# A change to a kernel

A Trainium2 kernel in raw Bass. Each change is traced through the code before it is run; then its result is given, and at the end why.

## The inputs

From the reference program:

~~~python
D_MODEL = 1024
BATCH = 1
SEQ = 256
DEPTH = 1
DEC_BATCH = 8
DEC_SEQ = 4
PAST_LEN = 2048
PAGE_SIZE = 128
LRU_WIDTH = D_MODEL
LRU_HEADS = 16
LRU_HEAD_DIM = LRU_WIDTH // LRU_HEADS
CONV_WIDTH = 4
LRU_C = 8.0
POOL_WIDTH = D_MODEL
POOL_WINDOWS = (2, 4, 8, 16)
POOL_GROUPS = len(POOL_WINDOWS)
POOL_GROUP_DIM = POOL_WIDTH // POOL_GROUPS
POOL_BUF = max(POOL_WINDOWS) - 1
N_EXPERTS = 32
TOP_K = 4
D_EXPERT = D_MODEL
SWIGLU_LIMIT = 7.0
SWIGLU_ALPHA = 1.702
PLE_DIM = 256
EPS = 1e-6
IN_COLS = LRU_WIDTH + POOL_WIDTH + 2 * D_MODEL
kernel_name = "hybrid_rglru_pool_moe_decode_step"
~~~

The reference program's inputs, by name, type and shape:

~~~text
x_prompt: float32 [1, 256, 1024]
x_sample: float32 [8, 4, 1024]
p_prompt: float32 [1, 1, 256, 256]
p_sample: float32 [1, 8, 4, 256]
state_lru_h: float32 [1, 8, 1024]
state_conv: float32 [1, 8, 3, 1024]
state_pool: float32 [1, 8, 15, 1024]
g_mix: float32 [1, 1024]
w_in: float32 [1, 1024, 4096]
conv_w: float32 [1, 4, 1024]
conv_b: float32 [1, 1024]
w_rg_a: float32 [1, 16, 64, 64]
b_rg_a: float32 [1, 1024]
w_rg_x: float32 [1, 16, 64, 64]
b_rg_x: float32 [1, 1024]
lru_lambda: float32 [1, 1024]
pool_w: float32 [1, 4, 256, 256]
pool_scale: float32 [1, 1024]
w_proj_a: float32 [1, 1024, 1024]
w_proj_b: float32 [1, 1024, 1024]
w_out: float32 [1, 1024, 1024]
g_moe: float32 [1, 1024]
w_router: float32 [1, 1024, 32]
b_router: float32 [1, 32]
w_gate_up: float32 [1, 32, 1024, 2048]
b_gate_up: float32 [1, 32, 2048]
w_down: float32 [1, 32, 1024, 1024]
b_down: float32 [1, 32, 1024]
g_ple: float32 [1, 1024]
w_ple_gate: float32 [1, 1024, 1024]
w_ple: float32 [1, 256, 1024]
g_ple_post: float32 [1, 1024]
g_final: float32 [1024]
~~~

## The kernel

This version passes the check below. Parts that the changes do not touch are left out, as marked.

~~~python
from contextlib import ExitStack
import concourse.bass as bass
from concourse import mybir
ALU = mybir.AluOpType
ACT = mybir.ActivationFunctionType
AX = mybir.AxisListType
F32 = mybir.dt.float32
BF16 = mybir.dt.bfloat16
I32 = mybir.dt.int32
U32 = mybir.dt.uint32
P = 128
D = 1024
KC = D // P
SEQ = 256
DB, DS = 8, 4
NTOK = SEQ + DB * DS
TT = 3
ROWS = [128, 128, 32]
TAIL = 48
CONV = 4
PB = 15
PG = 4
WIN = [2, 4, 8, 16]
HIST = DB * (PB + 1 + CONV - 1)
PLE = 256
EPS = 1e-6
NE = 32
TOPK = 4
CAP = 64
PASSES = -(-NTOK // CAP)
NCH = NE * PASSES
LIMIT, ALPHA = 7.0, 1.702
XA_W = (CONV - 1) + SEQ + DB * (CONV - 1 + DS)
XC_W = XA_W - (CONV - 1)
XB_W = PB + SEQ + DB * (PB + DS)
SLOTS = 6
FRONT = [("in", 0, 0), ("in", 2, 1), ("in", 1, 2), ("in", 3, 3), ("in", 4, 4), ("in", 5, 5),
         ("in", 6, 0), ("in", 7, 1), ("b", 0, 2), ("b", 1, 3), ("a", 0, 4), ("a", 1, 5),
         ("out", 0, 0), ("out", 1, 1)]
MOE_SLOT = [2, 3, 4, 5, 0, 1]
CHUNK_BANK = {"gate": 0, "hT": 0, "xT": 1, "up": 1, "x": 2, "out": 2}
B_S, B_Y = 3, [4, 5, 6]
PAIRS = NE // 2
GATE_LOADS, SMALL_LOADS = 4, 3
GU_PIECES, PIECES = KC // 2, KC // 2 + 2
BIAS_PARTS = 3
BIAS_ROWS = BIAS_PARTS * NE
V_GMIX, V_CW, V_CB, V_BRA, V_BRX, V_LAM, V_PS, V_GMOE, V_GPLE = 0, 8, 40, 48, 56, 64, 72, 80, 88
NVEC = 96
def front_pieces():
    uses, turn = [0] * SLOTS, {}
    for w, j, s in FRONT:
        turn[(w, j)] = (s, uses[s])
        uses[s] += 1
    return turn
def z_order():
    out = []
    for p in range(4):
        out += [2 * p, 2 * p + 1, 8 + 2 * p, 9 + 2 * p]
    return out + list(range(16, 32))
def plan_psum():
    turns, uses = {}, [0] * 8
    ring, at = [0, 1, 2, 7], [0]
    def take(name, bank=None):
        if bank is None:
            bank = ring[at[0] % 4]
            at[0] += 1
        turns[name] = (bank, uses[bank])
        uses[bank] += 1
    for c in range(KC - 1):
        take(("uT", c), [0, 1, 2, 7, 3, 4, 5][c])
    take("vec0", 6)
    take("rstd", 6)
    take(("uT", KC - 1), 0)
    take("vec1", 6)
    at[0] = 1
    order = z_order()
    for n, c in enumerate(order):
        take(("z", c))
        if n == 1:
            for i in range(3):
                take(("hist", i), 4 + i)
        if n % 4 == 3 and n < 16:
            for i in range(4):
                take(("gate", n // 4, i), 3 + i)
        if n % 4 == 1 and 4 < n < 20:
            for e in range(2):
                take(("pool", n // 4 - 1, e))
    for w, states in (("b", [0, 1]), ("a", [2])):
        for i in states:
            for h in range(2):
                take(("state", i, h))
        if w == "a":
            for t in range(TT):
                take(("pT", t))
        for c in range(KC):
            take((w, c))
    for t in range(TT):
        for half in range(2):
            take(("out", half, t))
        for h in range(2):
            if t:
                take(("xT", t - 1, h))
    take("logits")
    for h in range(2):
        take(("xT", TT - 1, h))
    take(("ple", 0, 0), 3)
    take(("ple", 0, 1), 4)
    take("rank")
    for i, name in enumerate([("ple", 2, 0), ("ple", 2, 1), ("ple", 1, 0), ("ple", 1, 1)]):
        take(name, 5 + i if i < 2 else 3 + i - 2)
    return turns, uses
def plan_tail():
    names = []
    for kind in ("x2T", "pg"):
        names += [(kind, t, h) for t in range(TT) for h in range(2)]
    return {name: (n % 8, n // 8) for n, name in enumerate(names)}
def chunk_turn(kind, n):
    turn = {"gate": 0, "hT": 1, "xT": 0, "up": 1, "x": -1, "out": 2}[kind]
    return CHUNK_BANK[kind], (max(0, 2 * n + turn) if isinstance(n, int) else n * 2 + turn)
def last_product(w, j):
    if w == "in":
        return ("z", [c for c in z_order() if c // 4 == j][-1])
    return ("out", j, TT - 1) if w == "out" else (w, 4 * j + 3)
def hybrid_layer(nc, x_prompt, x_sample, p_prompt, p_sample, state_lru_h, state_conv, state_pool,
                 g_mix, w_in, conv_w, conv_b, w_rg_a, b_rg_a, w_rg_x, b_rg_x, lru_lambda,
                 pool_w, pool_scale, w_proj_a, w_proj_b, w_out, g_moe, w_router, b_router,
                 w_gate_up, b_gate_up, w_down, b_down, g_ple, w_ple_gate, w_ple, g_ple_post, g_final,
                 y_prompt, y_sample, h_prompt, conv_prompt, pool_prompt, h_sample, conv_sample, pool_sample):
    piece_turn = front_pieces()
    turns, bank_uses = plan_psum()
    ctx = ExitStack()
    with ctx:
        def sb(name, shape, dt=F32):
            return ctx.enter_context(nc.sbuf_tensor(name, shape, dt))
        def sem(name):
            return ctx.enter_context(nc.semaphore(name))
        ps = ctx.enter_context(nc.psum_tensor("ps", [P, 8, 512], F32))
        ring = sb("ring", [P, SLOTS, KC, 512])
        x_tok = sb("x_tok", [P, TT, D])
        u_tok = sb("u_tok", [P, TT, D])
# ... lines 142 to 144 left out
        before = sb("before", [P, P], BF16)
# ... lines 146 to 149 left out
        gate_x = sb("gate_x", [P, KC, P])
        poolw = sb("poolw", [P, PG, 2, 256])
        wrouter = sb("wrouter", [P, KC, NE])
        brouter = sb("brouter", [P, NE])
# ... lines 154 to 158 left out
        hist_pool, hist_h, hist_conv = (hist[:, :, a:b] for a, b in
                                        ((0, DB * PB), (DB * PB, P), (P, HIST)))
        tail_a = sb("tail_a", [P, KC, TAIL])
        tail_b = sb("tail_b", [P, KC, TAIL])
        xa = sb("xa", [P, 2, 2 * XA_W])
        mixed = sb("mixed", [P, 2, NTOK])
        inv_count = sb("inv_count", [P, PB])
# ... lines 166 to 175 left out
        comb = sb("comb", [P, TT, NE])
        pick_d = sb("pick_d", [P, CAP], BF16)
        pick_gu = sb("pick_gu", [P, CAP], BF16)
        slot = sb("slot", [P, TT, NCH + 1])
        passes_f = sb("passes_f", [P, 4])
        passes_i = sb("passes_i", [P, 1], I32)
        flat_u = u_tok[:].rearrange("p t d -> p (t d)")
        flat_x = x_tok[:].rearrange("p t d -> p (t d)")
        xc, r_, i_, a_ = (flat_u[:, k * 2 * XC_W:(k + 1) * 2 * XC_W].rearrange("p (c w) -> p c w", c=2)
                          for k in range(4))
        xb, s1, s2 = (flat_x[:, k * 2 * XB_W:(k + 1) * 2 * XB_W].rearrange("p (c w) -> p c w", c=2)
                      for k in range(3))
        raw_hist = work[:, 3, 0:D]
        raw_conv = work[:, 3, D:2 * D]
        raw_vec = work[:, 4, 0:P]
        flat_w = work[:].rearrange("p a b -> p (a b)")
        state_z = flat_w[:, 0:2 * D].rearrange("p (i d) -> p i d", i=2)
        at = KC * NTOK
        bias = flat_w[:, at:at + 3 * D]
        at += 3 * D
        state_h = flat_w[:, at:at + D]
        bias_parts = flat_w[:, at:at + 3 * D // 2].bitcast(BF16)
        at += 3 * D // 2
        g_last = flat_w[:, at:at + D]
        ple = flat_w[:, 5 * KC * NTOK - TT * D:5 * KC * NTOK].rearrange("p (t d) -> p t d", t=TT)
        g_post = gate_x[:].rearrange("p c w -> p (c w)")
        p_tok = gate_a[:].rearrange("p c w -> p (c w)")[:, 0:TT * PLE].rearrange("p (t c) -> p t c", t=TT)
        wple = poolw[:].rearrange("p a b c -> p (a b c)").rearrange("p (k c) -> p k c", k=2)
        pT = mixed
        rstd_row = mixed[:, 0, :]
        square_row = xa[:].rearrange("p a b -> p (a b)")[:, 0:D]
        xg = flat_w[:, 0:KC * CAP].rearrange("p (c s) -> p c s", c=KC)
        gate = flat_w[:, 512:1024]
        up = flat_w[:, 1024:1536]
        sg = flat_w[:, 1536:2048]
        sel = flat_w[:, 2048:2048 + TT * CAP].rearrange("p (t s) -> p t s", s=CAP)
        hT = gate_a[:].rearrange("p c w -> p (c w)")[:, 0:KC * CAP].rearrange("p (c s) -> p c s", s=CAP)
        x_rows = gate_a[:].rearrange("p c w -> p (c w)")[:, 512:1024]
        used = poolw[:].rearrange("p a b c -> p (a b c)")
# ... lines 215 to 246 left out
        h_scanned = sem("h_scanned")
        ya_ready = sem("ya_ready")
        mixed_ready = sem("mixed_ready")
        merged_ready = sem("merged_ready")
        x_back = sem("x_back")
        state_stored = sem("state_stored")
        top_ready = sem("top_ready")
        member_ready = sem("member_ready")
# ... lines 255 to 260 left out
        hidden_ready = sem("hidden_ready")
        bias_cast = sem("bias_cast")
        bias_rest = sem("bias_rest")
        bias_landed = sem("bias_landed")
        t_landed = sem("tail_weights_landed")
        p_landed = sem("p_landed")
# ... lines 267 to 284 left out
        stat_set = sem("stat_set")
# ... lines 286 to 288 left out
        def tok(t):
            return slice(t * P, t * P + ROWS[t])
        def prompt_samples(buf, pad):
            return buf[:, pad:pad + SEQ], \
                buf[:, pad + SEQ:pad + SEQ + DB * (pad + DS)].rearrange("p (b w) -> p b w", b=DB)
        def quarter(q):
            rows = ring[:, MOE_SLOT[q // 2], :, :].rearrange("p a b -> p (a b)").rearrange("p (k c) -> p k c", k=4)
            return rows[:, 2 * (q % 2):2 * (q % 2) + 2, :]
        def whole_piece(q):
            return ring[:, MOE_SLOT[q], :, :].rearrange("p a b -> p (a b)")
        def column_half(name):
            t, half = (name[2], name[1]) if name[0] == "out" else (name[1], name[2])
            at = ROWS[t] * half if t == TT - 1 else 0
            return slice(at, at + ROWS[t])
        def wait_filled(eng, name):
            bank, turn = turns[name]
            eng.wait_ge(filled[bank], turn + 1)
            return bank
        def wait_read(eng, name):
            bank, turn = turns[name]
            eng.wait_ge(emptied[bank], turn + 1)
        def begin_chunk(eng, kind, n):
            bank, turn = chunk_turn(kind, n)
            eng.wait_ge(emptied[bank], turn + bank_uses[bank])
            return bank
        def chunk_filled(eng, kind, n):
            bank, turn = chunk_turn(kind, n)
            eng.wait_ge(filled[bank], turn + (bank_uses[bank] + 1))
            return bank
        def chunk_read(eng, kind, n):
            bank, turn = chunk_turn(kind, n)
            eng.wait_ge(emptied[bank], turn + (bank_uses[bank] + 1))
        def pair_bank(i):
            return B_Y[i % 3], i // 3
        tail_turns = plan_tail()
        def wait_tail_filled(eng, name):
            bank, turn = tail_turns[name]
            eng.wait_ge(t_filled[bank], turn + 1)
            return bank
        def wait_tail_read(eng, name):
            bank, turn = tail_turns[name]
            eng.wait_ge(t_emptied[bank], turn + 1)
        class Chain:
            def __init__(self, eng, s):
                self.eng, self.s, self.n = eng, s, 0
            def __call__(self, ins):
                ins.then_inc(self.s, 1)
                self.n += 1
                return self.n
            def need(self, n):
                self.eng.wait_ge(self.s, n)
            def link(self, ins):
                self.need(self(ins))
        FRONT_IN = {"in": w_in[0], "a": w_proj_a[0], "b": w_proj_b[0], "out": w_out[0]}
# ... lines 343 to 345 left out
        def load_vectors(eng, part):
            for at, v in shares[part]:
                rows = v.rearrange("a (c p) -> (a c) p", p=P) if v is not conv_w \
                    else v.rearrange("a k (c p) -> (a k c) p", p=P)
                eng.dma_start(raw_vec[at:at + rows.shape[0], :], rows).then_inc(vec_landed[part], 16)
        block = ctx.enter_context(nc.Block())
        @block.sync
        def _(sp):
            def piece(dst_slot, src):
                return sp.dma_start(ring[:, dst_slot, :, :], src.rearrange("(k p) c -> p k c", p=P))
            def front_piece_used(w, j):
                bank, turn = turns[last_product(w, j)]
                sp.wait_ge(filled[bank], turn + 1)
# ... lines 359 to 361 left out
            def half_piece(k0):
                rows = FRONT_IN["in"][P * k0:P * k0 + 4 * P, 0:512].rearrange("(k p) c -> p k c", p=P)
                return sp.dma_start(ring[:, FRONT[0][2], k0:k0 + 4, :], rows)
            half_piece(0).then_inc(first_landed, 16)
            half_piece(4).then_inc(landed[FRONT[0][2]], 16)
            holder = {FRONT[0][2]: FRONT[0][:2]}
            for w, j, s in FRONT[1:]:
# ... lines 369 to 385 left out
            def piece_used(q, n):
                if q == GU_PIECES - 1 or q == PIECES - 1:
                    chunk_filled(sp, "up" if q < GU_PIECES else "out", n - 1)
                else:
                    sp.wait_ge(piece_used_up[q], n)
            def expert_piece(q, e):
                if q < GU_PIECES:
                    src = gu_rows[bass.ds(e * D + 2 * P * q, 2 * P), :].rearrange("(p k) c -> p (k c)", k=2)
                else:
                    src = dn_rows[bass.ds(e * D + 4 * P * (q - GU_PIECES), 4 * P), :] \
                        .rearrange("(p k) c -> p (k c)", k=4)
                sp.dma_start(whole_piece(q), src).then_inc(piece_landed[q], 16)
# ... lines 398 to 416 left out
            for t in range(TT):
                sp.wait_ge(y_ready, t + 1)
                dst = y_prompt[0, P * t:P * t + P, :] if t < 2 else y_sample.rearrange("b t d -> (b t) d")
                sp.dma_start(dst, y_tok[0:ROWS[t], t, :]).then_inc(y_stored, 16)
            sp.wait_ge(y_stored, 16 * TT)
        @block.gpsimd
        def _(pool):
# ... lines 424 to 435 left out
            load_vectors(pool, 1)
            pool.wait_ge(landed[FRONT[0][2]], 16)
            for dst, src in ((raw_hist[0:DB * PB, :], state_pool[0].rearrange("b t d -> (b t) d")),
                             (raw_hist[DB * PB:P, :], state_lru_h[0]),
                             (raw_conv[0:DB * (CONV - 1), :], state_conv[0].rearrange("b t d -> (b t) d"))):
                pool.dma_start(dst, src).then_inc(hist_landed, 16)
            pool.wait_ge(mixed_ready, PG)
            pool.dma_start(pool_sample[0, :, 0:PB - DS, :], state_pool[0, :, DS:PB, :]).then_inc(state_stored, 16)
            pool.wait_ge(x_cleared, 1)
            for t in range(2):
                pool.dma_start(x_tok[:, t, :], x_prompt[0, P * t:P * t + P, :]).then_inc(x_back, 16)
            pool.dma_start(x_tok[0:32, 2, :], x_sample.rearrange("b t d -> (b t) d")).then_inc(x_back, 16)
            wait_filled(pool, ("gate", 3, 3))
            wait_filled(pool, ("pool", 3, 1))
            for t in range(2):
                pool.dma_start(p_tok[:, t, :], p_prompt[0, 0, P * t:P * t + P, :]).then_inc(p_landed, 16)
            pool.dma_start(p_tok[0:32, 2, :], p_sample[0].rearrange("b t d -> (b t) d")).then_inc(p_landed, 16)
            pool.dma_start(wple, w_ple[0].rearrange("(k p) c -> p k c", p=P)).then_inc(p_landed, 16)
            pool.dma_start(gain_pairs[:].rearrange("p (j k) -> p j k", k=2),
                           g_moe[0].rearrange("(j p k) -> p j k", p=P, k=2)).then_inc(gain_landed, 16)
            pool.dma_start(g_post, g_ple_post[0:1, :].partition_broadcast(P)).then_inc(g_post_landed, 16)
            for i in range(3):
                for h in range(2):
                    wait_read(pool, ("state", i, h))
            stores = [
                (conv_prompt[0, 0], state_z[13:16, 0, :]),
                (pool_prompt[0, 0], state_z[1:16, 1, :]),
                (h_prompt[0], state_h[15:16, :]),
            ]
            for b in range(DB):
                at = 16 + DS * b
                stores += [(conv_sample[0, b], state_z[at + 1:at + DS, 0, :]),
                           (pool_sample[0, b, PB - DS:PB, :], state_z[at:at + DS, 1, :]),
                           (h_sample[0, b:b + 1, :], state_h[at + DS - 1:at + DS, :])]
            for dst, src in stores:
                pool.dma_start(dst, src).then_inc(state_stored, 16)
            pool.wait_ge(state_stored, 16 * (len(stores) + 1))
            wait_filled(pool, ("a", KC - 1))
            for i in range(BIAS_PARTS):
                pool.dma_start(bias[NE * i:NE * i + NE, 0:2 * D], b_gate_up[0]).then_inc(bias_landed, 16)
                pool.dma_start(bias[NE * i:NE * i + NE, 2 * D:3 * D], b_down[0]).then_inc(bias_landed, 16)
            for half in range(2):
                wait_filled(pool, ("out", half, TT - 1))
            pool.dma_start(g_last, g_final.rearrange("(a d) -> a d", a=1).partition_broadcast(P)) \
                .then_inc(g_last_landed, 16)
            pool.wait_ge(g_last_landed, 16)
            pool.wait_ge(g_post_landed, 16)
            pool.wait_ge(gain_landed, 16)
            pool.wait_ge(p_landed, 16 * 4)
        @block.tensor
        def _(pe):
            def begin(name):
                bank, turn = turns[name]
                if turn:
                    pe.wait_ge(emptied[bank], turn)
                return bank
            def turn_block(bank, col, src, rows, width=P):
                return pe.transpose(ps[0:width, bank, col:col + rows], src, ident[0:rows, 0:rows])
            def product(name, pairs, out, ready=None):
                b = begin(name)
                for k, (lhs, rhs) in enumerate(pairs):
                    if ready is not None:
                        pe.wait_ge(ready, k + 1)
                    mm = pe.matmul(out(b), lhs, rhs, start=(k == 0), stop=(k == len(pairs) - 1))
                mm.then_inc(filled[b], 1)
            def wait_piece(w, j):
                s, turn = piece_turn[(w, j)]
                pe.wait_ge(landed[s], 16 * (turn + 1))
                return s
            def channel_block(name, s, c, rhs):
                col = (c % 4) * P
                if name == ("z", z_order()[0]):
                    b = begin(name)
                    for k in range(KC):
                        if k % 4 == 0:
                            pe.wait_ge(first_landed, 16) if k == 0 else pe.wait_ge(landed[s], 16)
                        wait_read(pe, ("uT", k))
                        mm = pe.matmul(ps[:, b, 0:NTOK], ring[:, s, k, col:col + P], rhs[:, k, :],
# ... lines 514 to 516 left out
                product(name, [(ring[:, s, k, col:col + P], rhs[:, k, :]) for k in range(KC)],
                        lambda b: ps[:, b, 0:NTOK])
            def column_products(kind, t, rows, weights):
                names = [("out", h, t) if kind == "out" else (kind, t, h) for h in range(2)]
                if t < TT - 1:
                    for name, w in zip(names, weights):
                        product(name, list(zip(rows, w)), lambda b: ps[0:ROWS[t], b, :],
                                merged_ready if name == ("out", 0, 0) else None)
                    return
                banks = [begin(name) for name in names]
                for k, row in enumerate(rows):
                    for name, w, b in zip(names, weights, banks):
                        mm = pe.matmul(ps[column_half(name), b, :], row, w[k], start=(k == 0),
                                       stop=(k == len(rows) - 1))
                        if k == len(rows) - 1:
                            mm.then_inc(filled[b], 1)
            pe.wait_ge(consts_set, 5)
            def turn_input(c, t):
                b = turns[("uT", c)][0]
                mm = turn_block(b, t * P, x_tok[0:ROWS[t], t, c * P:c * P + P], ROWS[t])
                if t == TT - 1:
                    mm.then_inc(filled[b], 1)
# ... lines 539 to 555 left out
            def turn_histories():
                pe.wait_ge(hist_landed, 16 * 3)
                for i in range(3):
                    b = begin(("hist", i))
                    for c in range(3 * i, min(3 * i + 3, KC)):
                        turn_block(b, (c % 3) * HIST, raw_hist[:, c * P:c * P + P], P)
                        mm = turn_block(b, (c % 3) * HIST + P, raw_conv[0:24, c * P:c * P + P], 24)
                    mm.then_inc(filled[b], 1)
            seen = {0}
            for n, c in enumerate(z_order()):
                s, _ = piece_turn[("in", c // 4)]
                if c // 4 not in seen:
                    wait_piece("in", c // 4)
                    seen.add(c // 4)
                channel_block(("z", c), s, c, uT)
                if n == 1:
                    pe.wait_ge(vec_landed[1], 16 * len(shares[1]))
                    b = begin("vec1")
                    turn_block(b, 0, raw_vec[0:NVEC, :], NVEC).then_inc(filled[b], 1)
                    turn_histories()
                if n % 4 == 3 and n < 16:
                    p = n // 4
                    if p == 0:
                        pe.wait_ge(gates_landed, 16 * GATE_LOADS)
                    pe.wait_ge(xc_ready, p + 1)
                    for i in range(4):
                        w = gate_a if i < 2 else gate_x
                        product(("gate", p, i), [(w[:, 2 * p + i % 2, :], xc[:, i % 2, :])],
                                lambda b: ps[:, b, 0:XC_W])
                if n % 4 == 1 and 4 < n < 20:
                    g = n // 4 - 1
                    if g == 0:
                        pe.wait_ge(small_landed, 16 * SMALL_LOADS)
                    pe.wait_ge(mixed_ready, g + 1)
                    for e in range(2):
                        product(("pool", g, e),
                                [(poolw[:, g, k, e * P:e * P + P], mixed[:, k, :]) for k in range(2)],
                                lambda b: ps[:, b, 0:NTOK])
            pe.wait_ge(ya_ready, PG)
            def turn_state(i, src):
                for h in range(2):
                    b = begin(("state", i, h))
                    for c in range(4):
                        mm = turn_block(b, c * P, src[:, 4 * h + c, :], P, TAIL)
                    mm.then_inc(filled[b], 1)
            turn_state(0, tail_a)
            turn_state(1, tail_b)
            wait_read(pe, ("pool", PG - 1, 0))
            wait_read(pe, ("pool", PG - 1, 1))
            for c in range(KC):
                s = wait_piece("b", c // 4)
# ... lines 607 to 618 left out
            def turn_residual(t):
                for h in range(2):
                    wait_read(pe, ("out", h, t))
                for h in range(2):
                    b = begin(("xT", t, h))
                    for c in range(4):
                        mm = turn_block(b, c * P, x_tok[0:ROWS[t], t, (4 * h + c) * P:(4 * h + c) * P + P], ROWS[t])
                    mm.then_inc(filled[b], 1)
            def router_logits(t):
                for h in range(2):
                    wait_read(pe, ("xT", t, h))
                M = min(ROWS[t], 64)
                for r in range(0, ROWS[t], M):
                    for k in range(KC):
                        mm = pe.matmul(ps[r:r + M, b, t * NE:t * NE + NE], uT[:, k, t * P + r:t * P + r + M],
                                       wrouter[:, k, :], start=(k == 0), stop=(k == KC - 1))
                return mm
# ... lines 636 to 648 left out
            def embed(t, halves):
                if t == TT - 1:
                    column_products("ple", t, [pT[:, k, tok(t)] for k in range(2)],
                                    [[wple[:, k, 512 * h:512 * h + 512] for k in range(2)] for h in range(2)])
                    return
                for h in halves:
                    product(("ple", t, h), [(pT[:, k, tok(t)], wple[:, k, 512 * h:512 * h + 512]) for k in range(2)],
                            lambda b: ps[0:ROWS[t], b, :])
# ... lines 657 to 667 left out
            def half(g):
                return slice(g * CAP, g * CAP + CAP)
            def gather(n):
                pe.wait_ge(sel_ready, n + 1)
                b = begin_chunk(pe, "x", n)
                for t in range(TT):
                    for g in range(2):
                        mm = pe.matmul(ps[half(g), b, :], sel[:, t, :], x_tok[:, t, 512 * g:512 * g + 512],
                                       start=(t == 0), stop=(t == TT - 1))
                mm.then_inc(filled[b], 1)
            def turn_rows(kind, n, blocks):
                b = begin_chunk(pe, kind, n)
                for j, block in enumerate(blocks):
                    mm = pe.transpose(ps[:, b, j * P:j * P + P], block, ident[:])
                mm.then_inc(filled[b], 1)
# ... lines 683 to 685 left out
            h_blocks = [h_fours[:, k, :] for k in range(4)]
            def begin_sums(kind, n, pick, at):
                b = begin_chunk(pe, kind, n)
                for g in range(2):
                    pe.matmul(ps[half(g), b, :], pick[0:BIAS_ROWS, :],
                              bias_parts[0:BIAS_ROWS, at + 512 * g:at + 512 * g + 512],
                              start=True, stop=False)
# ... lines 693 to 727 left out
            turn_rows("xT", 0, x_blocks)
            pe.wait_ge(bias_cast, BIAS_PARTS)
            pe.wait_ge(passes_ready, 1)
            passes = pe.value_load(passes_i[0:1, 0:1], min_val=1, max_val=PASSES)
# ... lines 732 to 766 left out
            def begin_tail(name):
                bank, turn = tail_turns[name]
                if turn:
                    pe.wait_ge(t_emptied[bank], turn)
                return bank
# ... lines 772 to 780 left out
            def gate_rows(k, h):
                return quarter(k // 2)[:, k % 2, 512 * h:512 * h + 512]
# ... lines 783 to 801 left out
        def _(act):
            step = Chain(act, act_step)
            load_vectors(act, 0)
            def square_sums(g, t, src, scratch):
                nc.scalar.activation(scratch[0:ROWS[t], :], src, ACT.Square,
                                     accum_out=stat[0:ROWS[t], g, 0, t:t + 1]).then_inc(squares[g], 1)
# ... lines 808 to 818 left out
            def z_block(name, buf, pad, hist, tail_buf):
                b = wait_filled(act, name)
                main, samples = prompt_samples(buf, pad)
                nc.scalar.copy(main, ps[:, b, 0:SEQ])
                nc.scalar.copy(samples[:, :, pad:], ps[:, b, SEQ:NTOK].rearrange("p (b t) -> p b t", b=DB))
                nc.scalar.copy(samples[:, :, 0:pad], hist.rearrange("p (b t) -> p b t", b=DB))
                nc.scalar.copy(tail_buf, ps[:, b, NTOK - TAIL:NTOK]).then_inc(emptied[b], 1)
            def z_lru(p, i):
                c = 2 * p + i
                z_block(("z", c), xa[:, p % 2, i * XA_W:(i + 1) * XA_W], CONV - 1, hist_conv[:, c, :],
                        tail_a[:, c, :])
            def z_pool(p, i):
                c = 2 * p + i
                act.wait_ge(mixed_ready, p) if p else act.wait_ge(pads_set, 1)
                z_block(("z", 8 + c), xb[:, i, :], PB, hist_pool[:, c, :], tail_b[:, c, :])
            def lru_gates(p):
                if p:
                    act.wait_ge(h_scanned, p)
                for i in range(4):
                    b = wait_filled(act, ("gate", p, i))
                    c = 2 * p + i % 2
                    dst, bias = (r_, V_BRA) if i < 2 else (i_, V_BRX)
                    nc.scalar.activation(dst[:, i % 2, :], ps[:, b, 0:XC_W], ACT.Sigmoid,
                                         bias=vec[:, bias + c:bias + c + 1]).then_inc(emptied[b], 1)
                if p == 0:
                    act.wait_ge(lam_set, 1)
                for i in range(2):
                    wait_read(act, ("gate", p, i))
                    nc.scalar.activation(a_[:, i, :], r_[:, i, :], ACT.Exp,
                                         scale=lam[:, 6, 2 * p + i:2 * p + i + 1])
                for i in range(2):
                    last = nc.scalar.activation(r_[:, i, :], r_[:, i, :], ACT.Tanh,
                                                scale=lam[:, 7, 2 * p + i:2 * p + i + 1])
                last.then_inc(decay_ready, 1)
            def lru_mult(p):
                act.wait_ge(square_ready, p + 1)
                nc.scalar.activation(r_.rearrange("p c w -> p (c w)"), xa[:, p % 2, 0:2 * XC_W], ACT.Sqrt) \
                    .then_inc(mult_ready, 1)
            def lru_out(p):
                act.wait_ge(h_scanned, p + 1)
                for i in range(2):
                    nc.scalar.copy(ya[:, 2 * p + i, 0:SEQ], xc[:, i, 0:SEQ])
                    last = nc.scalar.copy(ya[:, 2 * p + i, SEQ:NTOK].rearrange("p (b t) -> p b t", b=DB),
                                          xc[:, i, SEQ:XC_W].rearrange("p (b w) -> p b w", b=DB)[:, :, CONV - 1:])
                last.then_inc(ya_ready, 1)
            def pool_out(g):
                for e in range(2):
                    b = wait_filled(act, ("pool", g, e))
                    c = 2 * g + e
                    nc.scalar.activation(yb[:, c, :], ps[:, b, 0:NTOK], ACT.Identity,
                                         scale=vec[:, V_PS + c:V_PS + c + 1]).then_inc(emptied[b], 1)
            def z_gate(c):
                b = wait_filled(act, ("z", c))
                dst = ga[:, c - 16, :] if c < 24 else gb[:, c - 24, :]
                nc.scalar.activation(dst, ps[:, b, 0:NTOK], ACT.Sigmoid).then_inc(emptied[b], 1)
            for i in range(3):
                wait_read(act, ("hist", i))
            for p in range(4):
                z_lru(p, 0)
                if p:
                    lru_mult(p - 1)
                z_lru(p, 1)
                if p:
                    pool_out(p - 1)
                    lru_out(p - 1)
                z_pool(p, 0)
                z_pool(p, 1)
                lru_gates(p)
            z_gate(16)
            lru_mult(3)
            z_gate(17)
            pool_out(3)
            lru_out(3)
            for c in range(18, 32):
                z_gate(c)
            for i in range(3):
                for h in range(2):
                    b = wait_filled(act, ("state", i, h))
                    dst = state_h[0:TAIL, 512 * h:512 * h + 512] if i == 2 else \
                        state_z[0:TAIL, i, 512 * h:512 * h + 512]
                    nc.scalar.copy(dst, ps[0:TAIL, b, :]).then_inc(emptied[b], 1)
            for t in range(TT):
                b = wait_filled(act, ("pT", t))
                nc.scalar.copy(pT[:, :, tok(t)], ps[:, b, 0:2 * P].rearrange("p (k t) -> p k t", k=2)[:, :, 0:ROWS[t]]) \
                    .then_inc(emptied[b], 1)
            act.wait_ge(bias_landed, 16 * 2 * BIAS_PARTS)
            act.wait_ge(state_stored, 16 * (4 + 3 * DB))
            for i in range(BIAS_PARTS):
                rows = BIAS_ROWS - NE * i
                if i:
                    act.wait_ge(bias_rest, i)
                nc.scalar.copy(bias_parts[0:rows, :], bias[0:rows, :]).then_inc(bias_cast, 1)
            for t in range(TT):
                for half in range(2):
                    wait_read(act, ("out", half, t))
                square_sums(1, t, x_tok[0:ROWS[t], t, :], u_tok[:, t, :])
                act.wait_ge(means[1], t + 1)
                nc.scalar.activation(stat[0:ROWS[t], 1, 2, t:t + 1], stat[0:ROWS[t], 1, 1, t:t + 1], ACT.Sqrt) \
                    .then_inc(roots[1], 1)
            for t in range(TT):
                act.wait_ge(top_ready, t + 1)
                nc.scalar.activation(wts[0:ROWS[t], t, 0:TOPK], top[0:ROWS[t], t, 0:TOPK], ACT.Exp,
                                     bias=wts[0:ROWS[t], t, 6:7],
                                     accum_out=wts[0:ROWS[t], t, 4:5]).then_inc(wts_raw, 1)
            def embedded(t, h):
                b = wait_filled(act, ("ple", t, h))
                nc.scalar.copy(ple[0:ROWS[t], t, 512 * h:512 * h + 512], ps[column_half(("ple", t, h)), b, :]) \
                    .then_inc(emptied[b], 1)
            for t, h in ((0, 0), (0, 1), (2, 0), (2, 1), (1, 0)):
                embedded(t, h)
            def copy_inputs(n):
                b = chunk_filled(act, "x", n)
                nc.scalar.copy(x_rows, ps[:, b, :]).then_inc(emptied[b], 1)
            copy_inputs(0)
# ... lines 933 to 946 left out
            with act.Fori(0, passes) as c:
                with act.Fori(0, PAIRS) as e2:
                    m = c * PAIRS + e2
                    for i in range(2):
                        n = m * 2 + i
                        chunk_read(act, "gate", n)
                        nc.scalar.activation(sg, gate, ACT.Sigmoid, scale=ALPHA).then_inc(sig_ready, 1)
                        copy_inputs(n + 1)
                        if i == 1:
# ... lines 956 to 958 left out
                        b = chunk_filled(act, "out", n)
                        rows = o_pair[CAP * i:CAP * i + CAP, :]
                        nc.scalar.copy(rows[:, 0:512], ps[0:CAP, b, :])
                        nc.scalar.copy(rows[:, 512:1024], ps[CAP:2 * CAP, b, :]).then_inc(emptied[b], 1)
            for t in range(TT):
                for i in range(2 * TT):
# ... lines 965 to 973 left out
            for t in range(TT):
                R = ROWS[t]
# ... lines 976 to 990 left out
        def _(dve):
            step = Chain(dve, dve_step)
            V = nc.vector
# ... lines 994 to 1000 left out
            step.link(V.memset(xa[:].rearrange("p b (c w) -> p (b c) w", c=2)[:, :, 0:CONV - 1], 0.0))
            def mean(g, rows, cols):
                V.tensor_scalar(stat[0:rows, g, 1, cols], stat[0:rows, g, 0, cols], 1.0 / D, EPS,
                                ALU.mult, ALU.add).then_inc(means[g], 1)
# ... lines 1005 to 1034 left out
            L = [lam[:, k, :] for k in range(12)]
# ... lines 1036 to 1049 left out
            V.tensor_scalar(L[6], L[11], -8.0, None, ALU.mult)
            V.tensor_scalar(L[7], L[11], 8.0, None, ALU.mult).then_inc(lam_set, 1)
            def conv(p):
                for i in range(2):
                    wait_read(dve, ("z", 2 * p + i))
                if p:
                    dve.wait_ge(ya_ready, p)
                before_ = [0, 0]
                for k in range(CONV):
                    for i in range(2):
# ... lines 1060 to 1062 left out
                        if k == 0:
                            ins = V.tensor_scalar(xc[:, i, :], src, w, vec[:, V_CB + c:V_CB + c + 1],
                                                  ALU.mult, ALU.add)
                        else:
                            step.need(before_[i])
                            ins = V.scalar_tensor_tensor(out=xc[:, i, :], in0=src, scalar=w, in1=xc[:, i, :],
                                                         op0=ALU.mult, op1=ALU.add)
                        if k == CONV - 1 and i == 1:
                            ins.then_inc(xc_ready, 1)
                        else:
                            before_[i] = step(ins)
            def pooling(g):
# ... lines 1075 to 1077 left out
                for lev in range(g + 1):
                    sh = 1 << lev
                    lo = 2 * sh - 1
                    step.link(V.tensor_tensor(dst[:, :, lo:], src[:, :, lo:], src[:, :, lo - sh:XB_W - sh], ALU.add))
                    src, dst, spare = dst, (spare if lev == 0 else src), None
                w = WIN[g]
                head = src[:, :, PB:PB + w - 1]
# ... lines 1085 to 1089 left out
                V.scalar_tensor_tensor(out=mixed[:, :, 0:SEQ], in0=src[:, :, PB:PB + SEQ], scalar=1.0 / w,
                                       in1=xb[:, :, PB:PB + SEQ], op0=ALU.mult, op1=ALU.subtract)
                for i in range(2):
                    own = [prompt_samples(t[:, i, :], PB)[1][:, :, PB:] for t in (src, xb)]
                    last = V.scalar_tensor_tensor(out=mixed[:, i, SEQ:].rearrange("p (b t) -> p b t", b=DB),
                                                  in0=own[0], scalar=1.0 / w, in1=own[1],
                                                  op0=ALU.mult, op1=ALU.subtract)
                last.then_inc(mixed_ready, 1)
            def lru(p):
                dve.wait_ge(decay_ready, p + 1)
                sq = xa[:, p % 2, 0:2 * XC_W]
                flat = [t.rearrange("p c w -> p (c w)") for t in (a_, r_, i_, xc)]
                step.link(V.tensor_tensor(sq, flat[0], flat[0], ALU.mult))
                V.scalar_tensor_tensor(out=sq, in0=sq, scalar=1.0, in1=flat[1], op0=ALU.add, op1=ALU.mult) \
                    .then_inc(square_ready, 1)
                for i in range(2):
                    wait_read(dve, ("gate", p, 2 + i))
                step(V.tensor_tensor(flat[2], flat[2], flat[3], ALU.mult))
                step(V.memset(a_[:, :, SEQ:].rearrange("p c (b w) -> p c b w", b=DB)[:, :, :, CONV - 2:CONV - 1], 0.0))
                dve.wait_ge(mult_ready, p + 1)
                step(V.memset(xa[:, p % 2, :].rearrange("p (c w) -> p c w", c=2)[:, :, 0:CONV - 1], 0.0))
                step.link(V.memset(r_[:, :, 0:1], 1.0))
                step.link(V.tensor_tensor(flat[2], flat[2], flat[1], ALU.mult))
                step.link(V.tensor_copy(i_[:, :, SEQ:].rearrange("p c (b w) -> p c b w", b=DB)[:, :, :, CONV - 2],
                                        hist_h[:, 2 * p:2 * p + 2, :]))
                for i in range(2):
                    last = V.tensor_tensor_scan(out=xc[:, i, :], data0=a_[:, i, :], data1=i_[:, i, :], initial=0.0,
                                                op0=ALU.mult, op1=ALU.add)
                last.then_inc(h_scanned, 1)
            for p in range(4):
                conv(p)
                pooling(p)
                lru(p)
            dve.wait_ge(mixed_ready, PG)
            V.memset(x_tok[:, TT - 1, :], 0.0).then_inc(x_cleared, 1)
            for c in range(KC):
                b = wait_filled(dve, ("b", c))
                wait_read(dve, ("z", 24 + c))
                V.tensor_tensor(gb[:, c, :], gb[:, c, :], ps[:, b, 0:NTOK], ALU.mult).then_inc(emptied[b], 1)
            for c in range(KC):
                b = wait_filled(dve, ("a", c))
                wait_read(dve, ("z", 16 + c))
                V.tensor_tensor(ga[:, c, :], ga[:, c, :], ps[:, b, 0:NTOK], ALU.mult).then_inc(emptied[b], 1)
                wait_read(dve, ("a", c))
                V.tensor_tensor(ga[:, c, :], ga[:, c, :], gb[:, c, :], ALU.add).then_inc(merged_ready, 1)
            for i in range(1, BIAS_PARTS):
                rows = BIAS_ROWS - NE * i
                dve.wait_ge(bias_cast, i)
                V.tensor_tensor(bias[0:rows, :], bias[0:rows, :], bias_parts[0:rows, :], ALU.subtract) \
                    .then_inc(bias_rest, 1)
            dve.wait_ge(x_back, 16 * TT)
            def turned(dst, bank, t, at):
                return V.tensor_tensor(dst, ps[:, bank, :].rearrange("p (c t) -> p c t", c=4)[:, :, 0:ROWS[t]],
                                       vec[:, at:at + 4].unsqueeze(2).to_broadcast([P, 4, ROWS[t]]), ALU.mult)
            def inverse_root(g, t):
                R = ROWS[t]
                dve.wait_ge(squares[g], t + 1)
                mean(g, R, slice(t, t + 1))
                dve.wait_ge(roots[g], t + 1)
                return V.reciprocal(stat[0:R, g, 3, t:t + 1], stat[0:R, g, 2, t:t + 1])
            def add_out(t):
                for half in range(2):
                    b = wait_filled(dve, ("out", half, t))
                    x_half = x_tok[0:ROWS[t], t, 512 * half:512 * half + 512]
                    V.tensor_tensor(x_half, x_half, ps[column_half(("out", half, t)), b, :], ALU.add) \
                        .then_inc(emptied[b], 1)
            def channels_of(t):
                for h in range(2):
                    b = wait_filled(dve, ("xT", t, h))
                    turned(uT[:, 4 * h:4 * h + 4, tok(t)], b, t, V_GMOE + 4 * h).then_inc(emptied[b], 1)
            add_out(0)
            add_out(1)
            dve.wait_ge(state_stored, 16 * (4 + 3 * DB))
            channels_of(0)
            step(inverse_root(1, 0))
# ... lines 1165 to 1171 left out
            for t in range(TT):
                R = ROWS[t]
# ... lines 1174 to 1183 left out
            for t in range(TT):
                V.tensor_scalar(wts[0:ROWS[t], t, 6:7], top[0:ROWS[t], t, 0:1], -1.0, None, ALU.mult) \
                    .then_inc(top_ready, 1)
            step.need(last)
# ... lines 1188 to 1198 left out
            step.link(V.scalar_tensor_tensor(out=slot[:, :, 0:NE],
                                        in0=ps[:, b, 0:TT * NE].rearrange("p (t e) -> p t e", t=TT), scalar=1.0,
                                        in1=chosen[:], op0=ALU.add, op1=ALU.mult))
            step.link(V.tensor_scalar(slot[:, :, 0:NE], slot[:, :, 0:NE], -1.0, None, ALU.add))
            def select(n):
                for t in range(TT):
                    last = V.tensor_scalar(sel[:, t, :], iota_cap[:], slot[:, t, bass.ds(n, 1)]
                                           if not isinstance(n, int) else slot[:, t, n:n + 1],
                                           stat[:, 1, 3, t:t + 1], ALU.is_equal, ALU.mult)
                last.then_inc(sel_ready, 1)
            def pick_expert(dst, e):
                col = expert_col[0:BIAS_ROWS, bass.ds(e, 1)] if not isinstance(e, int) else expert_col[0:BIAS_ROWS, e:e + 1]
                return V.tensor_copy(dst[0:BIAS_ROWS, :], col.to_broadcast([BIAS_ROWS, CAP]))
# ... lines 1212 to 1230 left out
            def by_channel(bank):
                return ps[:, bank, :].rearrange("p (j g s) -> p g j s", j=4, g=2)
            def in_halves(buf):
                return buf.rearrange("p (g j) s -> p g j s", g=2)
            def gathered(n):
                b = chunk_filled(dve, "xT", n)
                V.tensor_tensor(in_halves(xg), by_channel(b), in_halves(xg_gain), ALU.mult).then_inc(emptied[b], 1)
# ... lines 1238 to 1244 left out
            for t in range(TT):
                R = ROWS[t]
# ... lines 1247 to 1253 left out
            with dve.Fori(0, passes) as c:
                with dve.Fori(0, PAIRS) as e2:
                    m = c * PAIRS + e2
                    for i in range(2):
# ... lines 1258 to 1270 left out
                        b = chunk_filled(dve, "gate", n)
                        V.tensor_scalar(gate, ps[:, b, :], LIMIT, None, ALU.min).then_inc(emptied[b], 1)
                        dve.wait_ge(sig_ready, n + 1)
                        V.tensor_tensor(gate, gate, sg, ALU.mult).then_inc(swish_ready, 1)
                        b = chunk_filled(dve, "up", n)
                        V.tensor_scalar(up, ps[:, b, :], LIMIT, -LIMIT, ALU.min, ALU.max).then_inc(emptied[b], 1)
# ... lines 1277 to 1300 left out
            for t in range(TT):
                R = ROWS[t]
# ... lines 1303 to 1314 left out
_INS = ["x_prompt", "x_sample", "p_prompt", "p_sample", "state_lru_h", "state_conv", "state_pool", "g_mix", "w_in",
# ... lines 1316 to 1318 left out
_OUTS = [(1, SEQ, D), (DB, DS, D), (1, 1, D), (1, 1, CONV - 1, D), (1, 1, PB, D),
         (1, DB, D), (1, DB, CONV - 1, D), (1, DB, PB, D)]
def kernel(**inputs):
# ... lines 1322 to 1327 left out
    for name in _INS:
        a = _np.ascontiguousarray(inputs[name])
        arrays[f"in_{name}"] = a
        args.append(nc.dram_tensor(f"in_{name}", a.shape, _mybir.dt.from_np(a.dtype), kind="ExternalInput").ap())
    for i, shape in enumerate(_OUTS):
        args.append(nc.dram_tensor(f"out_{i}", shape, F32, kind="ExternalOutput").ap())
# ... lines 1334 to 1337 left out
~~~

## The check

Each version is built for the chip and then run in the instruction-level simulator with its race detector on. The run must end, and the outputs must be finite and agree with the reference within bounds. A version can fail by a data race, a semaphore race, a deadlock, NaN or inf, wrong values, a read of memory that it has not written, or a refusal by the build. The simulator fills memory that was never written with NaN and refuses most reads of bytes that still belong to an earlier tile.

## Change 1, to the kernel above

~~~diff
--- before.py
+++ after.py
@@ -34,7 +34,7 @@
 XC_W = XA_W - (CONV - 1)
 XB_W = PB + SEQ + DB * (PB + DS)
 SLOTS = 6
-FRONT = [("in", 0, 0), ("in", 2, 1), ("in", 1, 2), ("in", 3, 3), ("in", 4, 4), ("in", 5, 5),
+FRONT = [("in", 0, 0), ("in", 2, 1), ("in", 4, 2), ("in", 1, 3), ("in", 3, 4), ("in", 5, 5),
          ("in", 6, 0), ("in", 7, 1), ("b", 0, 2), ("b", 1, 3), ("a", 0, 4), ("a", 1, 5),
          ("out", 0, 0), ("out", 1, 1)]
 MOE_SLOT = [2, 3, 4, 5, 0, 1]
@@ -56,8 +56,12 @@
 def z_order():
     out = []
     for p in range(4):
-        out += [2 * p, 2 * p + 1, 8 + 2 * p, 9 + 2 * p]
-    return out + list(range(16, 32))
+        out += [2 * p, 2 * p + 1, 8 + 2 * p, 9 + 2 * p, 16 + 2 * p, 17 + 2 * p]
+    return out + list(range(24, 32))
+def gates_behind(n):
+    return n // 6 if n % 6 == 5 and n < 24 else None
+def pool_behind(n):
+    return n // 6 - 1 if n % 6 == 1 and 6 < n < 30 else None
 def plan_psum():
     turns, uses = {}, [0] * 8
     ring, at = [0, 1, 2, 7], [0]
@@ -80,12 +84,12 @@
         if n == 1:
             for i in range(3):
                 take(("hist", i), 4 + i)
-        if n % 4 == 3 and n < 16:
+        if gates_behind(n) is not None:
             for i in range(4):
-                take(("gate", n // 4, i), 3 + i)
-        if n % 4 == 1 and 4 < n < 20:
+                take(("gate", gates_behind(n), i), 3 + i)
+        if pool_behind(n) is not None:
             for e in range(2):
-                take(("pool", n // 4 - 1, e))
+                take(("pool", pool_behind(n), e))
     for w, states in (("b", [0, 1]), ("a", [2])):
         for i in states:
             for h in range(2):
@@ -191,9 +195,9 @@
         flat_w = work[:].rearrange("p a b -> p (a b)")
         state_z = flat_w[:, 0:2 * D].rearrange("p (i d) -> p i d", i=2)
         at = KC * NTOK
-        bias = flat_w[:, at:at + 3 * D]
+        bias = flat_u[:, 0:3 * D]
         at += 3 * D
-        state_h = flat_w[:, at:at + D]
+        state_h = xa[:].rearrange("p a b -> p (a b)")[:, 0:D]
         bias_parts = flat_w[:, at:at + 3 * D // 2].bitcast(BF16)
         at += 3 * D // 2
         g_last = flat_w[:, at:at + D]
@@ -454,6 +458,10 @@
             pool.dma_start(gain_pairs[:].rearrange("p (j k) -> p j k", k=2),
                            g_moe[0].rearrange("(j p k) -> p j k", p=P, k=2)).then_inc(gain_landed, 16)
             pool.dma_start(g_post, g_ple_post[0:1, :].partition_broadcast(P)).then_inc(g_post_landed, 16)
+            pool.wait_ge(ya_ready, PG)
+            for i in range(BIAS_PARTS):
+                pool.dma_start(bias[NE * i:NE * i + NE, 0:2 * D], b_gate_up[0]).then_inc(bias_landed, 16)
+                pool.dma_start(bias[NE * i:NE * i + NE, 2 * D:3 * D], b_down[0]).then_inc(bias_landed, 16)
             for i in range(3):
                 for h in range(2):
                     wait_read(pool, ("state", i, h))
@@ -470,10 +478,6 @@
             for dst, src in stores:
                 pool.dma_start(dst, src).then_inc(state_stored, 16)
             pool.wait_ge(state_stored, 16 * (len(stores) + 1))
-            wait_filled(pool, ("a", KC - 1))
-            for i in range(BIAS_PARTS):
-                pool.dma_start(bias[NE * i:NE * i + NE, 0:2 * D], b_gate_up[0]).then_inc(bias_landed, 16)
-                pool.dma_start(bias[NE * i:NE * i + NE, 2 * D:3 * D], b_down[0]).then_inc(bias_landed, 16)
             for half in range(2):
                 wait_filled(pool, ("out", half, TT - 1))
             pool.dma_start(g_last, g_final.rearrange("(a d) -> a d", a=1).partition_broadcast(P)) \
@@ -573,8 +577,8 @@
                     b = begin("vec1")
                     turn_block(b, 0, raw_vec[0:NVEC, :], NVEC).then_inc(filled[b], 1)
                     turn_histories()
-                if n % 4 == 3 and n < 16:
-                    p = n // 4
+                p, g = gates_behind(n), pool_behind(n)
+                if p is not None:
                     if p == 0:
                         pe.wait_ge(gates_landed, 16 * GATE_LOADS)
                     pe.wait_ge(xc_ready, p + 1)
@@ -582,8 +586,7 @@
                         w = gate_a if i < 2 else gate_x
                         product(("gate", p, i), [(w[:, 2 * p + i % 2, :], xc[:, i % 2, :])],
                                 lambda b: ps[:, b, 0:XC_W])
-                if n % 4 == 1 and 4 < n < 20:
-                    g = n // 4 - 1
+                if g is not None:
                     if g == 0:
                         pe.wait_ge(small_landed, 16 * SMALL_LOADS)
                     pe.wait_ge(mixed_ready, g + 1)
@@ -883,13 +886,15 @@
                     lru_out(p - 1)
                 z_pool(p, 0)
                 z_pool(p, 1)
+                z_gate(16 + 2 * p)
+                z_gate(17 + 2 * p)
                 lru_gates(p)
-            z_gate(16)
+            z_gate(24)
             lru_mult(3)
-            z_gate(17)
+            z_gate(25)
             pool_out(3)
             lru_out(3)
-            for c in range(18, 32):
+            for c in range(26, 32):
                 z_gate(c)
             for i in range(3):
                 for h in range(2):
@@ -902,7 +907,7 @@
                 nc.scalar.copy(pT[:, :, tok(t)], ps[:, b, 0:2 * P].rearrange("p (k t) -> p k t", k=2)[:, :, 0:ROWS[t]]) \
                     .then_inc(emptied[b], 1)
             act.wait_ge(bias_landed, 16 * 2 * BIAS_PARTS)
-            act.wait_ge(state_stored, 16 * (4 + 3 * DB))
+            wait_filled(act, ("b", KC - 1))
             for i in range(BIAS_PARTS):
                 rows = BIAS_ROWS - NE * i
                 if i:
@@ -1132,11 +1137,12 @@
                 V.tensor_tensor(ga[:, c, :], ga[:, c, :], ps[:, b, 0:NTOK], ALU.mult).then_inc(emptied[b], 1)
                 wait_read(dve, ("a", c))
                 V.tensor_tensor(ga[:, c, :], ga[:, c, :], gb[:, c, :], ALU.add).then_inc(merged_ready, 1)
-            for i in range(1, BIAS_PARTS):
-                rows = BIAS_ROWS - NE * i
-                dve.wait_ge(bias_cast, i)
-                V.tensor_tensor(bias[0:rows, :], bias[0:rows, :], bias_parts[0:rows, :], ALU.subtract) \
-                    .then_inc(bias_rest, 1)
+                if c in (1, 3):
+                    i = (c + 1) // 2
+                    rows = BIAS_ROWS - NE * i
+                    dve.wait_ge(bias_cast, i)
+                    V.tensor_tensor(bias[0:rows, :], bias[0:rows, :], bias_parts[0:rows, :], ALU.subtract) \
+                        .then_inc(bias_rest, 1)
             dve.wait_ge(x_back, 16 * TT)
             def turned(dst, bank, t, at):
                 return V.tensor_tensor(dst, ps[:, bank, :].rearrange("p (c t) -> p c t", c=4)[:, :, 0:ROWS[t]],
~~~

### Trace

1. The diff, in order.
   - `FRONT`: in4 takes slot 2, in1 slot 3, in3 slot 4.
   - `z_order`: two gate blocks join each group. `gates_behind` and `pool_behind` replace the n%4 tests, in `plan_psum` and on PE.
   - `bias` moves to `flat_u[:, 0:3072]`; `state_h` moves to the first 1024 columns of `xa`.
   - Pool: the six bias loads move up, behind `ya_ready`; the wait on ("a", 7) goes.
   - ACT: z_gate calls are reordered. The `state_stored` wait before the casts becomes `wait_filled(act, ("b", KC - 1))`.
   - DVE: the two bias subtractions move into the `a` loop, at c = 1 and 3.

2. Order of blocks. Group 0 is 0,1,8,9,16,17; group 1 is 2,3,10,11,18,19; group 3 is 6,7,14,15,22,23; then 24..31. That is 24+8 = 32 blocks, each once. `gates_behind` fires at n=5,11,17,23 with p=0..3. `pool_behind` fires at n=7,13,19,25 with g=0..3. The plan and PE call the same helpers, and n%6 is never both 5 and 1, so the order within one n is not in doubt.

3. Weight slots. First uses on PE are in0 at n=0, in2 at n=2, in4 at n=4, in1 at n=12, in3 at n=14, in5 at n=16, in6 at n=24, in7 at n=28. `FRONT` loads in that order. Slot reuse follows `last_product`: in6 in slot 0 waits for z3 (n=7), in7 in slot 1 for z11 (n=9), b0 in slot 2 for z19 (n=11), b1 in slot 3 for z7 (n=19), a0 in slot 4 for z15 (n=21), a1 in slot 5 for z23 (n=23). These waits rise monotonically, and none depends on a piece that is later in the queue. The last holders of slots 2,3,4,5,0,1 stay b0,b1,a0,a1,out0,out1, so `MOE_SLOT` is unaffected. The loop body at 369 to 385 is left out.

4. PSUM ring. With `at[0] = 1`, z0 gets bank 1, z1 bank 2, z8 bank 7, z9 bank 0, z16 bank 1, z17 bank 2, then gates on 3..6. z2 takes bank 7, z3 bank 0, pool(0,0) bank 1, pool(0,1) bank 2, z10 bank 7. Does ACT drain in that order? ACT runs z2, lru_mult(0), z3, pool_out(0), lru_out(0), z10, z11, z18, z19, lru_gates(1). It matches. Total ring takes are still 32 z + 8 pool before the states, so the banks from ("state", 0, 0) on are those of before.

5. Could that interleaving deadlock? Gates(1) on PE wait for `xc_ready` 2; conv(1) waits for z2, z3 read and `ya_ready` 1, and ACT gives both before its z10. lru_mult(0) waits for `square_ready` 1, which needs `decay_ready` 1 from lru_gates(0); that now sits after z_gate(17), which PE fills at n=5 just before gates(0). At the end ACT runs lru_gates(3), z24, lru_mult(3), z25, pool_out(3), lru_out(3), z26; PE runs gates(3), z24, z25, pool(3), z26. There is no cycle.

6. Early gate writes. `raw_hist` and `raw_conv` lie in `work[:, 3]`, and `raw_vec` in `work[:, 4]`; `ga` and `gb` plausibly lie in those rows. z_gate(16) now writes at n=4 rather than after n=15. Is the raw history read by then? PE transposes vec1 and the histories after n=1. ACT opens with `wait_read(act, ("hist", i))` for all three, and it also waits for z16's fill, which comes after these transposes in PE's in-order completion. Whichever row is `ga`, the write lands after the reads.

7. Which work row does `bias_parts` touch? KC*NTOK = 2304. `at` still advances 3072 to 5376, so bias_parts occupies 5376:6912, within work row 2 (4608:6912). Old `state_h` was at 5376:6400 in the same row, written once ("state", 2) filled. That is planned after all b products and before the a products. Had row 2 held `ya`, the old version would have destroyed operands of the a products; so row 2 is the operand of b, `yb`. The new wait on ("b", 7) covers its last matmul, because matmuls complete in order, as the Trainium skill's page "TensorE: Matmul & The Clock Gate" states. The removed `state_stored` wait guarded the old `state_h` overlap, and that is gone.

8. `bias` in `u_tok`. xc, r_, i_, a_ take 4*2*312 = 2496 columns (XA_W = 315, XC_W = 312); bias takes 3072 of the 3072. Are all readers finished at `ya_ready` 4? lru_out(3) waits for `h_scanned` 4, which follows the last scans, and `ya_ready` is on its last copy; PE's gate products on xc were drained by ACT earlier. Columns 2496:3072 have no printed user other than ACT's square scratch, which is ACT work on either side of the loads. Afterwards, square_sums(1, t) writes `u_tok` on ACT behind the three casts, and the DVE subtractions are covered by `bias_rest` 2, waited for before cast 2. Six loads make 96, equal to 16*2*3.

9. `state_h` in `xa`: the buffer has 1260 columns and 1024 are used, by rows 0:48. The last DVE write to it is the pad memset in lru(3). That memset goes through `step`, and the following `step.link` waits for its count, before the scan that raises `h_scanned` to 4. ACT waits for that in lru_out(3), then copies state 2. The lru_mult(3) read is ACT's own and earlier. `square_row` aliases the same columns; its uses are left out. A use at the start is closed by the ordering above. A late ACT use after `top_ready` is ordered too: DVE waits for `state_stored` 16*28 = 448 before `channels_of(0)`, and raises `top_ready` later. The stores total 3+24+1 = 28.

10. Bias handshake inside the `a` loop. DVE at c=1 waits for `bias_cast` 1. ACT gets there after the state and pT copies and ("b", 7). PE's plan places state 2 and pT before a0, and they need only drains that DVE made in its b loop. So DVE blocking at c=1 holds up neither. Trip i=1: rows 64, subtract, `bias_rest` 1; ACT casts part 1, `bias_cast` 2. At c=3, i=2: rows 32, subtract, `bias_rest` 2; ACT casts part 2, count 3. The handshake can meanwhile stall PE only on ring banks. The arithmetic is unchanged.

11. Pool's queue. It now blocks on `ya_ready` 4 ahead of the state stores. ACT reaches lru_out(3) without anything Pool has yet to issue: p_tok, wple and the x reload are queued earlier. The removed wait on ("a", 7) guarded the old bias rows under `ya`, which are no longer written.

12. Weighing. No fault appears in the printed lines. The riskiest new access is the cast into `bias_parts` over `yb`, closed by `wait_filled(act, ("b", KC - 1))`; next is `state_h` over `xa`, closed by `h_scanned` 4. The unseen uses of `square_row` and `u_tok` leave some doubt. The forecast is a pass.

Verdict before the run: it passes the check (chance of passing: 83 in 100).

### Result

The version failed with a data race.

~~~text
RaceCondition: Single-core race (core 0)
WRITE(u_tok) without proper synchronization with prior op READ(u_tok) which is Activation instruction #163, but this WRITE is only synchronized with Activation instructions through #162.
Prior Instruction I-1811 : ACT TensorCopy wait:S[bias_rest]>=2 out=[dt.bfloat16@work_set+10752:[[23040, 32], [1, 3072]]] in=[dt.float32@u_tok_set:[[3072, 32], [1, 3072]]]  update:S[bias_cast]++1
Current Instruction I-1814 : ACT Activation wait:S[psum_emptied7]>=18 out=[dt.float32@u_tok_set:[[3072, 128], [1, 1024]], dt.float32@stat_set+12:[[60, 128], [1, 1]]] in=[dt.float32@x_tok_set:[[3072, 128], [1, 1024]], 0, 1, 0] func=ActivationFunctionType.Square  update:S[squares1]++1
~~~

## Trying a fix

The prior operation, Activation instruction #163 (I-1811), waits for `bias_rest` 2 and reads 32 rows by 3072 columns of `u_tok`: it is the third cast, `i = 2`. The current one, I-1814, is the first `square_sums(1, t, ...)`, whose scratch `u_tok[:, t, :]` overwrites columns 0:1024 of 128 rows. Its wait, `psum_emptied7` at 18, concerns an output bank. `bias_rest` 2 follows `bias_cast` 2, so ACT knows its casts only through #162. Nothing waits for the third. The line `bias = flat_u[:, 0:3 * D]` set this off: `bias` was in `work`, away from the scratch. Step 8 took issue order on ACT for completion. The repair has to supply completion of cast 3 before the first square. Waiting once after the cast loop covers all three squares and keeps the new placement.

~~~diff
--- before.py
+++ after.py
@@ -914,4 +914,5 @@
                     act.wait_ge(bias_rest, i)
                 nc.scalar.copy(bias_parts[0:rows, :], bias[0:rows, :]).then_inc(bias_cast, 1)
+            act.wait_ge(bias_cast, BIAS_PARTS)
             for t in range(TT):
                 for half in range(2):
~~~

The three casts each add one to `bias_cast`, so a wait for 3 proves the last read of `bias` finished before any square writes `u_tok`. The DVE subtractions are already covered by `bias_rest` 2, and the loads by `bias_landed` 96. The wait needs nothing beyond casts already issued on ACT, so it adds no cycle and changes no count. The remaining risk is a later conflict around `state_h` in `xa` or unseen uses of `work`; a pass is likely. Chance of passing: 88 in 100.

The patched version passed the check.

The pass confirms that waiting for the third cast's completion before the first Square removes the reported race, and that no second fault showed; the patched version was not run on a chip. The patch cures the fault. It gives up at most an overlap of that Square with the end of the cast; the change stays whole. The cause's "Nothing waits for the third" is false: PE has `pe.wait_ge(bias_cast, BIAS_PARTS)`; ACT lacked such a wait.

## Why change 1 failed

The message decides this pair: a later place in ACT's queue did not count as ordering the write after the read. Not every pair: `lru_gates` lets Tanh overwrite `r_` after Exp, with no printed wait on that Exp. Before the change the two shared no bytes. A chip's harm is unclear: the Trainium skill calls ScalarE's queue strict FIFO, and the same-engine SBUF hazard it measures is a read after a write.

The trace in hindsight. Step 8 went wrong. It met the exact pair and closed it with "square_sums(1, t) writes `u_tok` on ACT behind the three casts", and called the `u_tok` scratch "ACT work on either side of the loads". The printed code shows the gap: cast 3 raises `bias_cast` to 3, and the only printed waiter for `BIAS_PARTS` is `pe.wait_ge(bias_cast, BIAS_PARTS)` on PE. The kernel's `step.need`, and ACT's `wait_read(act, ("gate", p, i))` before reading its own `r_`, show that this kernel waits for a same-engine write before reading it, so queue order alone should not have been taken as safe. The patched version gives ACT a wait of its own for the third cast.

Step 9's "ACT's own and earlier" uses the same reasoning; there `h_scanned` 4 closes it, because DVE's scans follow `mult_ready` 4, which lru_mult(3)'s Sqrt raises on completion. Step 8's count, "3072 of the 3072", is right, and it means that the scratch `u_tok[:, 0, :]` lies wholly inside the columns of `bias`. Step 12's "No fault appears in the printed lines" is false for the reason given for step 8: the cast and the Square are both printed. Step 10's "they need only drains that DVE made in its b loop" is false for the last of them: in the ring of four banks, ("pT", 2) takes the bank of ("state", 2, 0), which ACT drains. Its conclusion holds, since ACT makes that copy before the pT copies.

To carry over. When a buffer is moved onto memory that the same engine later uses as scratch, look for a wait on the completion of the last old reader; here an earlier place in that engine's queue was not enough.
